# A change to a kernel

A Trainium2 kernel in raw Bass. Each change is traced through the code before it is run; then its result is given, and at the end why.

## The inputs

From the reference program:

~~~python
D_MODEL = 1024
BATCH = 1
SEQ = 256
DEPTH = 2
HEAD_DIM = 64
ATTN_HEADS = 8
ATTN_WIDTH = ATTN_HEADS * HEAD_DIM
GLA_HEADS = 4
GLA_DK = 64
GLA_DV = 128
GLA_K_WIDTH = GLA_HEADS * GLA_DK
GLA_V_WIDTH = GLA_HEADS * GLA_DV
GLA_GATE_RANK = 16
GLA_TAU = 16.0
GLA_CHUNK = 64
MIX_WIDTH = ATTN_WIDTH + GLA_V_WIDTH
IN_WIDTH = 3 * ATTN_WIDTH + 2 * GLA_K_WIDTH + 2 * GLA_V_WIDTH + GLA_GATE_RANK
D_FF = -(-8 * D_MODEL // (3 * 256)) * 256
ROPE_THETA = 500000.0
ROPE_DIM = HEAD_DIM // 4
DILATED_PATTERNS = ((128, 1), (512, 4), (2048, 16))
N_PATTERNS = len(DILATED_PATTERNS)
N_KEYS = DILATED_PATTERNS[0][0] // DILATED_PATTERNS[0][1] + 1
Q_BLOCK = 128
RMS_EPS = 1e-6
F32 = jnp.float32
DEPTH_2 = 1
N_HEADS_FOX = 8
N_HEADS_MOBA = 8
FOX_WIDTH = N_HEADS_FOX * HEAD_DIM
MOBA_WIDTH = N_HEADS_MOBA * HEAD_DIM
MIX_WIDTH_2 = FOX_WIDTH + MOBA_WIDTH
IN_WIDTH_2 = 3 * FOX_WIDTH + 3 * MOBA_WIDTH + N_HEADS_FOX
MOBA_BLOCK = 256
MOBA_TOPK = 3
MOBA_Q_CHUNK = 64
TOP_K = 4
def setup_inputs(seed=0):
    out = dict(first_inputs(seed))
    for name, value in second_inputs(seed + 1).items():
        if name != "x":
            out[name + "_2"] = value
    return out
def setup_inputs(seed=0):
    import zlib
    import numpy as np
    out = dict(_drawn_inputs(seed))
    spreads = {}
    factors = {'b_ada_2': 4.525,
     'g_pre_mix_2': 6.004,
     'g_post_mix_2': 5.861,
     'b_forget_2': 8.0,
     'rel_bias_2': 3.91,
     'g_pre_ffn_2': 2.726,
     'g_post_ffn_2': 8.0,
     'b_router_2': 6.478,
     'b_gate_up_2': 8.0,
     'b_down_2': 52.876}
    for name, (base, spread) in spreads.items():
        noise = np.random.default_rng([zlib.crc32(name.encode()), seed]).standard_normal(out[name].shape)
        drawn = base * np.exp(spread * noise) if base else spread * noise
        out[name] = jnp.asarray(drawn.astype(out[name].dtype))
    for name, factor in factors.items():
        out[name] = (out[name] * factor).astype(out[name].dtype)
    return out
~~~

## The kernel

This version passes the check below. Parts that the changes do not touch are left out, as marked.

~~~python
# ... lines 1 to 3 stand in the diff
from concourse import mybir
P = 128
S = 256
T = S // P
D = 1024
KD = D // P
L = 2
HD = 64
AH = 8
# ... lines 13 to 19 left out
NE, TOPK = 32, 4
SLOTS = 64
PARTS = S // SLOTS
FIRST = 1
MIXED = -(-(NE + FIRST * (PARTS - 1)) // 2)
SAME = S * TOPK // (SLOTS + 1)
LEAD = (NE - SAME) // 2
LEADS = 3, LEAD - 1
# ... lines 28 to 33 stand in the diff
ROPE = 16
THETA = 500000.0
BUCKETS, MAXDIST = 32, 128
ALIGN = 32
BANK = 512
SLOT = 4096
DENSE_SLOTS = 3
# ... lines 41 to 43 left out
DN_BLOCKS = 3
# ... lines 45 to 50 left out
ADA_STEPS = 3 * D // ADA_W * KD
# ... lines 52 to 61 left out
for _name, _n in (("ident", P), ("before", P), ("before_pair", P), ("iota", LISTED), ("over", 1), ("upto_full", 1),
# ... lines 63 to 70 left out
def constants():
    c = {k: np.zeros((P, b - a), np.float32) for k, (a, b) in CONST.items()}
    i = np.arange(P)
    c["ident"][i, i] = 1
    half = ROPE // 2
    for h in range(0, P, HD):
        for d in range(half):
            c["rotate"][h + d + half, h + d] = -1
            c["rotate"][h + d, h + d + half] = 1
    c["upto"][:] = i[:, None] <= i[None, :]
    c["before"][:] = i[:, None] < i[None, :]
    c["flip"][i, P - 1 - i] = 1
    inv = np.float32(THETA) ** (-(np.arange(half, dtype=np.float32) * np.float32(2)) / np.float32(ROPE))
# ... lines 84 to 110 left out
    part, e, never = i // NE, i % NE, 4.0 * S
# ... lines 112 to 114 left out
    order = part // 2 * NE + e
# ... lines 116 to 119 left out
    for h in range(2):
        c["bias_to"][i // NE % 2 == h, h * SLOTS:(h + 1) * SLOTS] = 1
# ... lines 122 to 124 left out
PER = dict(
# ... lines 126 to 132 left out
    gla_diff=LEVELS, gla_abs=LEVELS, gla_decay=LEVELS, gla_qe=LEVELS, gla_ke=LEVELS,
    gla_scores=LEVELS + 1, gla_merged=LEVELS + 1, gla_done=1, gla_square=1, zeros_set=1,
    mix_done=OUT_CHUNKS + 1, dn_done=DN_CHUNKS + 1, gu_done=GU_CHUNKS, silu_done=GU_CHUNKS, act_done=GU_CHUNKS,
    ht_coarse=2, ht_fine=2 + T, w_coarse=len(IN_SPLIT) + 1 + GU_CHUNKS + DN_CHUNKS,
    w_fine=len(IN_SPLIT) + 1 + GU_CHUNKS + DN_CHUNKS, hidden_t=GU_CHUNKS,
    hidden_coarse=GU_CHUNKS, hidden_fine=GU_CHUNKS,
    c_silu=1, ada_used=ADA_STEPS, ada_mod=2, ada_rows=1, ada_cols=1,
# ... lines 140 to 146 stand in the diff
EARLY, DEALT = (2, 1), (5, 3, 3, 2, 3, 2, 2, 1)
assert sum(EARLY) + DEALT[0] == KD and sum(DEALT[1:4]) == KD and sum(DEALT[4:]) == KD
MIX_AT, MIX_TILE = (1, OUT_CHUNKS + 1), (OUT_CHUNKS, OUT_CHUNKS + 1)
DN_TAIL = DN_CHUNKS - 2
DN_AT, DN_TILE = [n + 1 + (n >= DN_TAIL) for n in range(DN_CHUNKS)], (DN_TAIL + 1, DN_CHUNKS + 1)
PRE_MIX, ATTN, GLA, POST_MIX, PRE_FFN, POST_FFN = range(6)
IN_ORDER_2 = (0, 1, 2, 3, 5, 4)
USED_2 = [("q_proj", L, 1), ("k_proj", L, 1), ("v_proj", L, 1), ("q_proj", L, 2), ("v_proj", L, 2)]
EXPERT_SLOT, SPARE_SLOT = (0, 1, 3, 4, 2, 5), (RING, RING + 1)
EXPERT_SLOTS = RING + len(SPARE_SLOT)
FIRST_UP, FIRST_DOWN = ((3, 4, 2, 5), (0, 1, 3, 4)), ((SPARE_SLOT[0], 2), (SPARE_SLOT[1], 5))
FIRST_LOADS = [sum(s == n for pair in FIRST_UP + FIRST_DOWN for s in pair) for n in range(EXPERT_SLOTS)]
EXPERT_RING = (0, 1, 3, 4, SPARE_SLOT[0], 2, SPARE_SLOT[1], 5)
def expert_slots():
    at, filled, groups, plan = 0, list(FIRST_LOADS), [[0] * EXPERT_SLOTS for _ in LEADS], {}
    def take(slots):
        out = []
        for s in slots:
# ... lines 165 to 167 left out
    for m in range(1, LEAD + 1):
        if m in LEADS:
            slots = [EXPERT_RING[(at + n) % EXPERT_SLOTS] for n in range(CHUNKS_SAME)]
            plan["single", LEADS.index(m)] = [(s, filled[s], tuple(g[s] for g in groups)) for s in slots]
            for s in slots:
# ... lines 173 to 175 left out
        plan["mixed", m] = take([EXPERT_RING[(at + n % ring) % EXPERT_SLOTS] for n in range(CHUNKS_MIXED)])
        at += CHUNKS_MIXED
    return plan
EXPERT_PLAN = expert_slots()
# ... lines 180 to 189 left out
def program(nc, A, const, out):
    ctx = ExitStack()
    with ctx:
# ... lines 193 to 198 left out
        def pb(name):
            return ctx.enter_context(nc.psum_tensor(name, [P, 2, BANK], F32))
        X = sb("X", [P, T, D])
        XN = sb("XN", [P, T, D])
# ... lines 203 to 213 left out
        POSTG = sb("POSTG", [P, 2, D])
# ... lines 215 to 220 left out
        eps, half = sb("eps", [P, 8]), sb("half", [P, 8])
# ... lines 222 to 225 left out
        PA, PB, PC, PD = (pb(n) for n in ("PA", "PB", "PC", "PD"))
# ... lines 227 to 229 left out
        ident = k_("ident")
# ... lines 231 to 234 left out
        gl = lambda a, n: gla[:, a:a + n]
        V = [ar(5120, AW), gl(6656, AW)]
        GKT = gl(0, 512).rearrange("p (a s) -> p a s", a=2)
        GQ, GB, DIFF, EDEC = (gl(1024 + 512 * n, 512).rearrange("p (a s) -> p a s", a=2) for n in range(4))
        LA = EDEC
        QE = gl(3072, 1024).rearrange("p (u a s) -> p u a s", u=2, a=2)
        KE = ring[:, 5, 1024:2048].rearrange("p (u a s) -> p u a s", u=2, a=2)
        GV, GRS = (gl(4096 + 1024 * n, 1024).rearrange("p (t n) -> p t n", t=T) for n in (0, 1))
        MERGED = ring[:, 5, 0:T * GH * P].rearrange("p (t h n) -> p t h n", t=T, h=GH)
        ACROSS = gl(6144, 512).rearrange("p (h n) -> p h n", h=GH)
# ... lines 245 to 249 left out
        INC_LAYER = [half_rows(ring_r[:, 5, 2 * D:3 * D]), ACTC[:, 4 * D // S:5 * D // S, :]]
        INC_BLOCK = [ACTC[:, 2 * D // S:3 * D // S, :], ACTC[:, 4 * D // S:5 * D // S, :]]
        GROWS = ring[0:NROWS, RING - 1, 0:P]
        OUTC, OUTF = ACTC[:, KD:2 * KD, :], ACTF[:, 0:KD, :]
        SG = gl(FB * S, 2 * P * T).rearrange("p (t n) -> p t n", t=T)
        HID = gl(FB * S + 2 * P * T, 4 * P * T).rearrange("p (u t n) -> p u t n", u=2, t=T)
        ADAB = prob[:, :, :].rearrange("p a n -> p (a n)").rearrange("p (u n) -> p u n", u=ADA_BUFFERS)
        ASUM = ring[:, 5, 0:3 * D]
        JUNK = [gl(FB * S, D), prob[:, :, :].rearrange("p a n -> p (a n)")[:, 0:D]]
        MINMAX, SUM, RSUM = (soft[:, n, :] for n in range(3))
        QF, KF, VF = (ar(0, 1024).rearrange("p (b s) -> p b s", s=S), ar(1024, 1024).rearrange("p (b s) -> p b s", s=S),
                      [ar(3072 + AW * t, AW) for t in range(T)])
        r5 = lambda a, n: ring[:, 5, a:a + n]
        GATES = [r5(3 * D, D), r5(2 * D, D)]
        QB, KB, VB = (r5(0, 1024).rearrange("p (b s) -> p b s", s=S), r5(1024, 1024).rearrange("p (b s) -> p b s", s=S),
                      [r5(3072 + AW * t, AW) for t in range(T)])
        BIAS_B = gl(0, AH * 3 * P).rearrange("p (h n) -> p h n", h=AH)
        BIAS_F = gl(AH * 3 * P, AH * 3 * P).rearrange("p (h n) -> p h n", h=AH)
        FLIPPED = BIAS_F
        ADAROWS = gl(0, 2 * D)
        WF = sb("WF", [P, KD, AH])
        WR = sb("WR", [P, KD, NE])
        REL = sb("REL", [BUCKETS + 1, AH])
        DIST = gla[0:AH, 2 * D:2 * D + 2 * S]
# ... lines 274 to 277 left out
        brow = sb("brow", [P, NE + AH])
        LF = sb("LF", [P, 3, T, AH])
        ROWS = XN[:, :, :].rearrange("p t (c r i) -> p t c r i", r=UP_ROWS, i=P)
# ... lines 281 to 283 left out
        YP = POSTG[:, 0, :]
        WT = ar(0, S)
        SELG = ar(256, S).rearrange("p (t e n) -> p t e n", t=T, e=2)
        WG = ar(512, S).rearrange("p (t e n) -> p t e n", t=T, e=2)
        arena_slot = ar(FB * S - SLOT, SLOT)
        expert_slot = [ring[:, s, :] for s in range(RING)] + [consts_slot[:, :], arena_slot]
        BIASES = gl(0, D)
# ... lines 291 to 297 stand in the diff
        RK = gl(6432, T * P).rearrange("p (t n) -> p t n", t=T)
        GATE = gl(6688, T * P).rearrange("p (t n) -> p t n", t=T)
        PERM = gl(6944, LISTED)
        FLAGS, PLACES = gl(7016, 2), gl(7018, 4)
        NPAIRS, FIRST_FULL = gl(7120, 3), gl(7124, 2)
        PAIRF = gl(7024, MIXED)
        OTHER = gl(7048, LISTED)
        LISTS = 4 + LISTED
        rt = gl(4 * D, T * (5 * NE + 32 + P)).rearrange("p (t n) -> p t n", t=T)
        LOG = lambda t: rt[:, t, 0:NE]
        HOT = lambda t: rt[:, t, NE:5 * NE].rearrange("p (j e) -> p j e", j=TOPK)
        TOP = lambda t: rt[:, t, 5 * NE:5 * NE + 8]
        TOPF = lambda t: rt[:, t, 5 * NE + 8:5 * NE + 8 + TOPK]
        PROBS = lambda t: rt[:, t, 5 * NE + 16:5 * NE + 16 + TOPK]
        TSUM = lambda t, n: rt[:, t, 5 * NE + 24 + n:5 * NE + 25 + n]
        MASK = lambda t: rt[:, t, 5 * NE + 32:5 * NE + 32 + P]
# ... lines 314 to 316 left out
        S_ = {}
# ... lines 318 to 320 left out
        for name in (*PER, *PERG, "chunk_used"):
# ... lines 322 to 324 left out
        (rel_ready, small_loaded, dist_done, dist_copied, dist_stored, flipped_loaded, flipped_done, bias_b_ready,
# ... lines 326 to 328 left out
         items_ready, gated_rows, bias_coarse, bias_chosen) = (sem(n) for n in (
# ... lines 330 to 333 left out
             "parted_t zeroed_parted perm_ready items_done items_ready gated_rows bias_coarse bias_chosen").split())
        wfull = [sem(f"weights_loaded_{s}") for s in range(DENSE_SLOTS)]
        afull = [sem(f"ada_loaded_{s}") for s in range(ADA_BUFFERS)]
        ident_loaded, const_loaded, x_loaded, gains_loaded, narrow_loaded = (
            sem(n) for n in ("ident_loaded", "const_loaded", "x_loaded", "gains_loaded", "narrow_loaded"))
# ... lines 339 to 343 left out
        def pair_(name, G, k):
            return S_[name], G * PERG[name] + k
# ... lines 346 to 353 left out
        def split(l, k):
            width = SLOT
            if k < OUT:
                i, to = (IN_SPLIT_2 if l is L else IN_SPLIT)[k], DENSE_SLOTS + k % 2
            elif k == OUT:
                i, to = IN_CHUNKS + OUT_CHUNKS - 1, DENSE_SLOTS + 1
            else:
                n = k - GU
                i, to = IN_CHUNKS + OUT_CHUNKS + n, DENSE_SLOTS + n % 2
                if k >= DN:
                    width = min(DN_BLOCKS, FB - DN_BLOCKS * (k - DN)) * D
# ... lines 365 to 367 left out
        def gate_up_bank(i):
            return PC if i == 0 else (PD, PA)[i % 2]
        def st(row, ev, a, b):
            return stat[:, row, 8 * ev + a:8 * ev + b]
        def attention(h):
            n = h % AH
            q, k, val, bias, pair = (QF, KF, VF, BIAS_F, PC) if h < AH else (QB, KB, VB, BIAS_B, PB)
# ... lines 375 to 398 left out
        def _(sp):
# ... lines 400 to 443 left out
            def used(n):
# ... lines 445 to 460 left out
            def load_mixed(m, others, behind):
                G, start = m + others, m * CHUNKS_MIXED + others * CHUNKS_SAME
                slots = [s for s, _, _ in EXPERT_PLAN["mixed", m if isinstance(m, int) else LEAD]]
# ... lines 464 to 472 left out
            def load_one(h, lead, group):
                G, start = h + lead, lead * CHUNKS_MIXED + h * CHUNKS_SAME
                slots = [s for s, _, _ in EXPERT_PLAN["single", group]]
# ... lines 476 to 497 left out
        def _(pool):
            steps = [0]
            def inverse_rms(l, ev, a, b, squares, ready):
# ... lines 501 to 505 left out
                nc.gpsimd.tensor_tensor(st(2, ev, a, b), st(1, ev, a, b), half[:, a:b], ALU.pow).then_inc(ready, 1)
# ... lines 507 to 512 left out
            nc.gpsimd.memset(half[:, :], -0.5).then_inc(filled, 1)
# ... lines 514 to 518 left out
            with pool.Fori(0, L) as l:
# ... lines 520 to 539 left out
                pool.dma_start(POSTG[:, 0, :], row("mix_post_norm").broadcast_to((P, D))).then_inc(S_["post_gains"], 16)
                pool.dma_start(POSTG[:, 1, :], row("ffn_post_norm").broadcast_to((P, D))).then_inc(S_["post_gains"], 16)
# ... lines 542 to 553 left out
            pool.dma_start(WF[:, :, :], A["w_in_2"][0, :, IN_CHUNKS * BANK:].rearrange("(c p) n -> p c n", p=P)) \
                .then_inc(narrow_loaded, 16)
            pool.dma_start(WR[:, :, :], A["w_router_2"][0].rearrange("(c p) n -> p c n", p=P)).then_inc(narrow_loaded, 16)
            steps[0] = T
            for n in range(2):
                pool.dma_start(ADAROWS[:, n * D:(n + 1) * D], A["b_ada_2"][0:1, (3 * n + 2) * D:(3 * n + 3) * D]
                               .broadcast_to((P, D))).then_inc(ada_rows_loaded, 16)
            pool.dma_start(POSTG[:, 0, :], A["g_post_mix_2"].broadcast_to((P, D))).then_inc(gates_loaded, 16)
            pool.dma_start(POSTG[:, 1, :], A["g_post_ffn_2"].broadcast_to((P, D))).then_inc(gates_loaded, 16)
# ... lines 563 to 576 left out
            pool.dma_start(BD, A["b_down_2"][0]).then_inc(narrow_loaded, 16)
            norms(L, 1, POST_FFN, None)
        @block.scalar
        def _(act):
# ... lines 581 to 587 left out
            def square(src, t, ev, done):
                A_(JUNK[t], src, ACT.Square, scale=D ** -0.5, accum_out=st(0, ev, t, t + 1)).then_inc(S_[done], 1)
# ... lines 590 to 607 left out
            def fill_ht(l, n, halves=range(2)):
                for half in halves:
                    act.wait_ge(*upto(("transposed_a", "transposed_b")[half], l, n + 1))
# ... lines 611 to 623 left out
            def coarse(l, k):
# ... lines 625 to 631 left out
                A_(to, w, ACT.Copy).then_inc(S_["w_coarse"], 1)
# ... lines 633 to 650 left out
            def decay(l, n):
# ... lines 652 to 657 left out
                A_(EDEC[:, :, :], DIFF[:, :, :], ACT.Exp, scale=-1.0 / TAU).then_inc(S_["gla_decay"], 1)
# ... lines 659 to 662 left out
            act.dma_start(brow[:, 0:NE], A["b_router_2"].broadcast_to((P, NE))).then_inc(small_loaded, 16)
            act.dma_start(brow[:, NE:NE + AH], A["b_forget_2"].broadcast_to((P, AH))).then_inc(small_loaded, 16)
            with act.Fori(0, L) as l:
# ... lines 666 to 669 left out
                A_(QRAW.rearrange("p b s -> p (b s)"), banks(PC), ACT.Copy).then_inc(S_["q_raw"], 1)
# ... lines 671 to 676 left out
                A_(KRAW.rearrange("p b s -> p (b s)"), banks(PA), ACT.Copy).then_inc(S_["k_raw"], 1)
                act.wait_ge(*upto("gv_proj", l, 1))
                A_(GV[:, 0, :], PC[:, 0, :], ACT.Copy).then_inc(S_["gv_ready"], 1)
# ... lines 680 to 684 left out
                A_(DIFF[:, :, :], DIFF[:, :, :], ACT.Exp, scale=-1.0).then_inc(S_["z_step"], 1)
                act.wait_ge(*upto("z_step", l, 2))
                A_(DIFF[:, :, :], DIFF[:, :, :], ACT.Ln, bias=1.0).then_inc(S_["z_step"], 1)
# ... lines 688 to 691 left out
                A_(GKT.rearrange("p a s -> p (a s)"), PB[:, 1, :], ACT.Copy).then_inc(S_["gqk_ready"], 1)
                for h in range(AH):
# ... lines 694 to 700 left out
                    A_(prob[:, 2 + h % 2, :], PA[:, 0, 0:3 * P], ACT.Copy).then_inc(S_["probs_ready"], 1)
                    if h == 0:
                        act.wait_ge(*upto("gv_proj", l, 2))
                        A_(GV[:, 1, :], PA[:, 1, :], ACT.Copy).then_inc(S_["gv_ready"], 1)
                    if h == 3:
                        act.wait_ge(*upto("gr_proj", l, 1))
                        A_(GRS[:, 0, :], PA[:, 1, :], ACT.Copy).then_inc(S_["gr_ready"], 1)
# ... lines 708 to 716 left out
                A_(ar(1024, 1024), banks(PD), ACT.Square, scale=GDV ** -0.5).then_inc(S_["gla_square"], 1)
# ... lines 718 to 740 left out
                A_(modc[:, bass.ds(l, 1), :], PC[:, 0:1, 0:2 * KD], ACT.Copy).then_inc(S_["ada_cols"], 1)
# ... lines 742 to 744 left out
            def take(pair, done, n, q, k, val):
                if q is not None:
                    act.wait_ge(*upto("q_proj", L, n))
                    A_(q.rearrange("p b s -> p (b s)"), banks(pair), ACT.Copy, scale=-SCALE).then_inc(S_["q_ready"], 1)
                elif k is not None:
                    act.wait_ge(*upto("k_proj", L, n))
                    A_(k.rearrange("p b s -> p (b s)"), banks(pair), ACT.Copy).then_inc(S_["k_ready"], 1)
                else:
                    act.wait_ge(*upto("v_proj", L, n))
                    for t in range(T):
                        last = A_(val[t], pair[:, t, :], ACT.Copy)
                    last.then_inc(S_["v_ready"], 1)
            def take_flipped(n):
                act.wait_ge(flipped_done, n + 1)
                act.wait_ge(gates_biased, 1)
                A_(BIAS_B.rearrange("p h n -> p (h n)")[:, n * D:(n + 1) * D], banks(PD), ACT.Copy).then_inc(bias_b_ready, 1)
            take(PC, "q_proj", 1, QF, None, None)
# ... lines 762 to 764 left out
            A_(LF[:, 1], LF[:, 1], ACT.Exp, scale=-1.0).then_inc(forget_step, 1)
            act.wait_ge(forget_step, 2)
            A_(LF[:, 1], LF[:, 1], ACT.Ln, bias=1.0).then_inc(forget_step, 1)
            act.wait_ge(dist_done, 1)
            A_(DIST, PD[0:AH, 0, :], ACT.Copy).then_inc(dist_copied, 1)
            take(PA, "k_proj", 1, None, KF, None)
            take_flipped(0)
            take(PC, "v_proj", 1, None, None, VF)
# ... lines 773 to 777 left out
            take(PC, "v_proj", 2, None, None, VB)
            def take_half(b):
                act.wait_ge(*upto("k_proj", L, 2 + b))
                A_(KB[:, 2 * b:2 * b + 2, :].rearrange("p b s -> p (b s)"), PA[:, b, :], ACT.Copy).then_inc(S_["k_ready"], 1)
# ... lines 782 to 787 left out
            for h in range(2 * AH):
# ... lines 789 to 793 left out
                A_(prob[:, 2 + h % 2, :], PA[:, h % 2, 0:3 * P], ACT.Copy).then_inc(S_["probs_ready"], 1)
# ... lines 795 to 797 left out
            for t in range(T):
                act.wait_ge(*upto(("transposed_a", "transposed_b")[t], L, 4))
                A_(ROWS[:, t], banks((PC, PD)[t]).rearrange("p (c i r) -> p c r i", i=P, r=UP_ROWS), ACT.Copy)                     .then_inc(S_["ht_act"], 1)
            act.wait_ge(top_ready, 1)
            for t in range(T):
                last = A_(PROBS(t), TOP(t)[:, 0:TOPK], ACT.Exp, bias=TSUM(t, 0), accum_out=TSUM(t, 1))
            last.then_inc(top_exp, 1)
            act.wait_ge(*upto("ht_act", L, 4 + 2 * T))
            for t in range(T):
                last = A_(banks((PC, PD)[t]).rearrange("p (c n) -> p c n", n=P), times(ident, 1, KD), ACT.Copy, scale=0.0)
            last.then_inc(zeroed_parted, 1)
            act.wait_ge(parted_t, 1)
            A_(PARTED.rearrange("p u s -> p (u s)"), PB[:, 1, :], ACT.Copy).then_inc(zeroed_parted, 1)
# ... lines 811 to 832 stand in the diff
        @block.vector
        def _(dve):
            v = nc.vector
            steps = [0]
            def then(l, ins):
                ins.then_inc(S_["dve_step"], 1)
                steps[0] += 1
# ... lines 840 to 843 left out
            def fill_rows(l, t):
                dve.wait_ge(*upto(("transposed_a", "transposed_b")[t], l, 3))
                for c in range(KD // 2, KD):
                    rows, src = slice(t * P, (t + 1) * P), (PA, PB)[t][:, 1, (c - KD // 2) * P:(c - KD // 2 + 1) * P]
                    if l is not L:
                        last = v.tensor_scalar(HTC[:, c, rows], src, GC[:, 2 * KD + c:2 * KD + c + 1], None, ALU.mult)
                    else:
                        last = v.tensor_scalar(HT[:, c, rows], src, cols[:, 2, c:c + 1], cols[:, 3, c:c + 1], ALU.mult, ALU.add)
                last.then_inc(S_["ht_dve"], 1)
            def fill_fine(l, t):
                dve.wait_ge(*upto("ht_dve", l, 4 + t + 1))
                dve.wait_ge(*upto("ht_act", l, 4 + t + 1))
                for c in range(KD):
                    at = slice((c % 4) * P, (c % 4 + 1) * P)
                    last = v.scalar_tensor_tensor(HTF[:, t, c, :], (PA, PB)[t][:, c // 4, at],
                                                  GC[:, 2 * KD + c:2 * KD + c + 1], HTC[:, c, t * P:(t + 1) * P],
                                                  ALU.mult, ALU.subtract)
                last.then_inc(S_["ht_fine"], 1)
            def residual(l, n, post, pre):
                for t in range(T):
                    if t == 0 and l is not L:
                        dve.wait_ge(*upto("post_gains", l, 32))
                    dve.wait_ge(*upto("sq_post", l, T * n + t + 1))
                    then(l, v.tensor_tensor(XN[:, t, :], banks((PC, PD)[t]), POSTG[:, n, :], ALU.mult))
# ... lines 868 to 871 left out
                    v.scalar_tensor_tensor(X[:, t, :], XN[:, t, :], st(2, post, t, t + 1), X[:, t, :], ALU.mult, ALU.add) \
                        .then_inc(S_["x_ready"], 1)
                    if behind and l is not L:
                        fill_fine(l, t - 1)
                    if pre is not None:
                        normed(l, n + 1, pre, t)
            def fill_ht(l, n, halves=range(2)):
                for half in halves:
                    dve.wait_ge(*upto(("transposed_a", "transposed_b")[half], l, n + 1))
                    if half == 0 and l is not L:
                        dve.wait_ge(*upto("gains_ready", l, 1))
                    for b in range(2):
                        c, src = 4 * half + 2 + b, (PA, PB)[half][:, 1, b * S:(b + 1) * S]
                        if l is not L:
# ... lines 886 to 889 left out
                        else:
                            last = v.tensor_scalar(HT[:, c, :], src, cols[:, n, c:c + 1], cols[:, n + 1, c:c + 1],
                                                   ALU.mult, ALU.add)
                    last.then_inc(S_["ht_dve"], 1)
            def rows_fine(l, n, rest, parts):
                dve.wait_ge(*upto("ht_coarse", l, n + 1))
                for half, rounding in enumerate(parts):
                    rows = slice(half * KD // len(parts), (half + 1) * KD // len(parts))
                    last = v.tensor_tensor(rest[:, rows, :], HT[:, rows, :], rounding, ALU.subtract)
                last.then_inc(S_["ht_fine"], 1)
            def fine(l, k):
                _, w, rest, rounding = split(l, k)
                dve.wait_ge(*upto("w_coarse", l, k + 1))
                v.tensor_tensor(rest, w, rounding, ALU.subtract).then_inc(S_["w_fine"], 1)
# ... lines 904 to 914 left out
            def hidden_fine(l, i):
                dve.wait_ge(*upto("hidden_coarse", l, i + 1))
                two = slice(2 * i, 2 * i + 2)
                v.tensor_tensor(ACTF[:, two, :].rearrange("p f s -> p (f s)"), PB[:, i % 2, :], ACTC[:, two, :].rearrange("p f s -> p (f s)"),
                                ALU.subtract).then_inc(S_["hidden_fine"], 1)
            def rope(l, raw, rot, cos, sin, tmp, add, ready):
# ... lines 921 to 928 left out
                add().then_inc(S_[ready], 1)
# ... lines 930 to 983 left out
            v.tensor_copy(gain_all[:, :], PD[:, 0, 0:NROWS]).then_inc(gains_kept, 1)
# ... lines 985 to 988 left out
            with dve.Fori(0, L) as l:
# ... lines 990 to 1028 left out
                attended(0, PC, 0).then_inc(S_["attn_out"], 1)
# ... lines 1030 to 1035 left out
                v.tensor_reduce(st(0, GLA, 0, T * GH), ar(1024, 1024).rearrange("p (g n) -> p g n", n=GDV), X_AXIS,
                                ALU.add).then_inc(S_["sq_gla"], 1)
# ... lines 1038 to 1070 left out
                v.tensor_copy(ring[:, 5, bass.ds(3 * D - l * D, D)], banks(PA)).then_inc(S_["ada_rows"], 1)
# ... lines 1072 to 1101 left out
            v.tensor_tensor(LF[:, 0], PB[:, 0, 0:T * AH].rearrange("p (t h) -> p t h", t=T),
                            times(brow[:, NE:NE + AH], 1, T), ALU.add).then_inc(forget_in, 1)
            dve.wait_ge(forget_step, 3)
            then(L, v.tensor_scalar(LF[:, 0], LF[:, 0], 0.0, None, ALU.min))
            v.tensor_tensor(LF[:, 0], LF[:, 0], LF[:, 1], ALU.subtract).then_inc(log_forget, 1)
# ... lines 1107 to 1136 left out
            def select(G, slot_of, gate_of):
# ... lines 1138 to 1140 left out
                last.then_inc(S_["selected"], 1)
                dve.wait_ge(*pair_("selected", G, 1))
                for t in range(T):
                    last = v.tensor_tensor(WG[:, t], SELG[:, t], times(gate_of(t), 2, SLOTS), ALU.mult)
                last.then_inc(S_["sel_ready"], 1)
# ... lines 1146 to 1166 left out
            for t in range(T):
                last = v.tensor_copy(MASK(t)[:, NE:P].rearrange("p (r e) -> p r e", e=NE), times(MASK(t)[:, 0:NE], 1, PARTS - 1))
            last.then_inc(mask_ready, 1)
            def flags():
                dve.wait_ge(mask_ready, 1)
                dve.wait_ge(router_counts, 2)
                count = PA[:, 0, 2 * NE:2 * NE + 1]
# ... lines 1174 to 1176 left out
                for t in range(T):
                    last = v.scalar_tensor_tensor(RK[:, t, 0:NE], PA[:, 0, t * NE:(t + 1) * NE], 1.0, MASK(t)[:, 0:NE], ALU.add, ALU.mult)
                then(L, last)
                for t in range(T):
                    for r in range(1, PARTS):
                        last = v.tensor_scalar(RK[:, t, r * NE:(r + 1) * NE], RK[:, t, 0:NE], float(-r * SLOTS), None, ALU.add)
# ... lines 1183 to 1192 left out
            for t in range(T):
                last = v.tensor_tensor(HOT(t), HOT(t), times(PROBS(t), 2, NE), ALU.mult)
            then(L, last)
            for t in range(T):
                last = v.tensor_reduce(GATE[:, t, 0:NE], HOT(t).rearrange("p j e -> p e j"), X_AXIS, ALU.add)
            then(L, last)
            for t in range(T):
                last = v.tensor_copy(GATE[:, t, NE:P].rearrange("p (r e) -> p r e", e=NE), times(GATE[:, t, 0:NE], 1, PARTS - 1))
# ... lines 1201 to 1204 left out
            v.tensor_tensor(PLACES[:, 1:2], PLACES[:, 1:2], k_("odd"), ALU.add)
            then(L, v.tensor_scalar(PAIRF[:, 1:SAME], k_("iota")[:, 1:SAME], 4.0, PLACES[:, 3:4], ALU.mult, ALU.is_lt))
            then(L, v.tensor_reduce(NPAIRS[:, 1:2], PAIRF[:, 0:SAME], X_AXIS, ALU.add))
            v.tensor_scalar(FIRST_FULL[:, 0:1], NPAIRS[:, 1:2], 2.0, None, ALU.mult)
            v.tensor_scalar(FIRST_FULL[:, 1:2], NPAIRS[:, 1:2], 2.0, 2.0 * LEADS[0], ALU.mult, ALU.add)
            then(L, v.tensor_scalar(OTHER[:, 4:5], PLACES[:, 3:4], 0.5, NPAIRS[:, 1:2], ALU.mult, ALU.subtract))
# ... lines 1211 to 1215 left out
            v.tensor_tensor(PLACES[:, 1:2], PLACES[:, 1:2], OTHER[:, 2:3], ALU.add)
            then(L, v.tensor_tensor(PLACES[:, 0:1], PLACES[:, 0:1], OTHER[:, 0:1], ALU.add))
            then(L, v.tensor_tensor(PLACES[:, 0:1], PLACES[:, 0:1], OTHER[:, 3:4], ALU.add))
            v.tensor_scalar(PERM, k_("iota"), PLACES[:, 0:1], FLAGS[:, 0:1], ALU.is_equal, ALU.mult)
            then(L, v.tensor_scalar(OTHER, k_("iota"), PLACES[:, 1:2], FLAGS[:, 1:2], ALU.is_equal, ALU.mult))
            v.tensor_tensor(PERM, PERM, OTHER, ALU.add).then_inc(perm_ready, 1)
            then(L, v.tensor_scalar(PAIRF, k_("pairs"), PLACES[:, 2:3], None, ALU.is_lt))
            then(L, v.tensor_reduce(NPAIRS[:, 0:1], PAIRF, X_AXIS, ALU.add))
# ... lines 1224 to 1229 left out
            def take_rows(G):
                dve.wait_ge(*pair_("gathered", G, 2))
                v.tensor_copy(XT[:, KD // 2:KD, :].rearrange("p c n -> p (c n)"), PB[:, 1, :]).then_inc(S_["xt_dve"], 1)
            dve.wait_ge(items_ready, 1)
            select(0, lambda t: SLOT_OF[:, t, 0:2], lambda t: GATE_OF[:, t, 0:2])
            mixed, same, late = pair_counts(dve)
            def select_biases(G):
                for x in range(2):
# ... lines 1238 to 1259 stand in the diff
                        select(G + 1, lambda t: SLOT_OF[:, t, bass.ds(2 * G + 2, 2)], lambda t: GATE_OF[:, t, bass.ds(2 * G + 2, 2)])
                take_rows(G + 1)
                dve.wait_ge(S_["chunk_used"], used)
                v.tensor_copy(YP[:, BANK:D], PB[:, 0, :]).then_inc(S_["yp_dve"], 1)
                select_biases(G + 1)
            with dve.Fori(0, LEADS[0]) as m:
                items_pair(m, m * CHUNKS_MIXED + CHUNKS_MIXED)
            with dve.Fori(0, same) as h:
                items_pair(h + LEADS[0], h * CHUNKS_SAME + (LEADS[0] * CHUNKS_MIXED + CHUNKS_SAME))
            with dve.Fori(*LEADS) as m:
                items_pair(m + same, m * CHUNKS_MIXED + same * CHUNKS_SAME + CHUNKS_MIXED)
            with dve.Fori(0, late) as h:
                items_pair(h + same + LEADS[1], (h + same) * CHUNKS_SAME + (LEADS[1] * CHUNKS_MIXED + CHUNKS_SAME))
            with dve.Fori(LEADS[1], mixed) as m:
                items_pair(m + same + late, m * CHUNKS_MIXED + (same + late) * CHUNKS_SAME + CHUNKS_MIXED)
            residual(L, 1, POST_FFN, None)
        @block.tensor
        def _(pe):
            mm = nc.tensor.matmul
            def keep_busy(bank, n):
                for _ in range(n):
                    mm(bank[:, 0:S], ident, K[:, 0:S], start=True, stop=True)
# ... lines 1282 to 1292 left out
            def transpose(t, c):
                pair, b = (PA, c) if c < KD // 2 else (PB, c - KD // 2)
                return nc.tensor.transpose(pair[:, b // 2, (b % 2) * S + t * P:(b % 2) * S + (t + 1) * P],
                                           XN[:, t, c * P:(c + 1) * P], ident)
            def transpose_mixed(l, half):
                if half == 0 and l is not L:
                    pe.wait_ge(*upto("gr_ready", l, 2))
                pe.wait_ge(*upto("mixed_ready", l, half + 1))
                for t in range(T):
                    for c in range(half * KD // 2, (half + 1) * KD // 2):
                        last = transpose(t, c)
                last.then_inc(S_[("transposed_a", "transposed_b")[half]], 1)
            def transpose_rows(l, t):
                pe.wait_ge(*upto("pre_ready", l, T + t + 1))
                for c in range(KD):
                    last = nc.tensor.transpose((PA, PB)[t][:, c // 4, (c % 4) * P:(c % 4 + 1) * P],
                                               XN[:, t, c * P:(c + 1) * P], ident)
# ... lines 1310 to 1314 left out
            def project_t(l, i, pair, done, blocks=range(4)):
                w = weights(l, i)
                w = w.rearrange("p (c n) -> p c n", n=BANK)
                for b in blocks:
# ... lines 1319 to 1440 left out
            nc.tensor.transpose(PD[:, 0, 0:NROWS], GROWS, ident[0:NROWS, 0:NROWS]).then_inc(gains_t, 1)
            pe.wait_ge(filled, 2)
            with pe.Fori(0, L) as l:
# ... lines 1444 to 1520 left out
                tail, one, both = DN_BLOCKS * DN_TAIL, ((0,), (1,)), range(T)
# ... lines 1522 to 1567 left out
            pe.wait_ge(narrow_loaded, 32)
# ... lines 1569 to 1574 left out
            mm(PD[0:AH, 0, :], REL[:, :], k_("bucket", BUCKETS + 1), start=True, stop=True).then_inc(dist_done, 1)
# ... lines 1576 to 1583 left out
            project_split(L, 0, PC, "v_proj")
# ... lines 1585 to 1589 left out
            project_split(L, 1, PC, "v_proj")
            pe.wait_ge(bias_b_ready, 3)
            pe.wait_ge(forget_cum, 1)
            for h in range(AH):
                row = (PD, PB)[h // 4][:, h % 4 // 2, (h % 2) * S:(h % 2 + 1) * S]
# ... lines 1595 to 1618 left out
            for t in range(T):
# ... lines 1620 to 1624 left out
                for c in range(KD):
                    last = mm(PA[:, 0, t * NE:(t + 1) * NE], HT[:, c, t * P:(t + 1) * P], WR[:, c, :], start=c == 0,
# ... lines 1627 to 1629 left out
            for t in range(T):
                for c in range(KD):
                    last = nc.tensor.transpose(banks((PC, PD)[t])[:, c * P:(c + 1) * P], HT[:, c, t * P:(t + 1) * P], ident)
# ... lines 1633 to 1635 left out
            mm(PA[:, 0, 0:NE], k_("before"), MASK(0)[:, 0:NE], start=True, stop=True)
            mm(PA[:, 0, NE:2 * NE], ones[:, :], MASK(0)[:, 0:NE], start=True, stop=False)
            mm(PA[:, 0, NE:2 * NE], k_("before"), MASK(1)[:, 0:NE], start=False, stop=True)
            for t in range(T):
                last = mm(PA[:, 0, 2 * NE:2 * NE + 1], MASK(t), ones[:, 0:1], start=t == 0, stop=t == T - 1)
            last.then_inc(router_counts, 1)
            pe.wait_ge(flags_ready, 1)
            mm(PB[:, 0, 0:1], k_("before"), FLAGS[:, 0:1], start=True, stop=True)
            mm(PB[:, 0, 1:2], k_("before_pair"), FLAGS[:, 1:2], start=True, stop=True)
            mm(PB[:, 0, 2:4], ones[:, :], FLAGS, start=True, stop=True).then_inc(router_counts, 1)
            pe.wait_ge(routed, 1)
            keep_busy(PA[:, 1, :], 3)
            pe.wait_ge(gated_rows, 1)
            for t in range(T):
# ... lines 1650 to 1663 stand in the diff
            pe.wait_ge(zeroed_parted, 2)
            pe.wait_ge(perm_ready, 1)
            for u in range(2):
                for t in range(T):
                    mm(PB[:, 0, LISTS + (T * u + t) * LISTED:LISTS + (T * u + t + 1) * LISTED], PARTED[:, u, t * P:(t + 1) * P], PERM,
                       start=True, stop=True)
            mm(PB[:, 0, 4:4 + LISTED], k_("expert").broadcast_to((P, P)), PERM, start=True, stop=True).then_inc(items_done, 1)
            def gate_up_chunk(x, k, slot, loaded):
                pe.wait_ge(efull[slot], loaded)
                for c in (2 * k, 2 * k + 1):
                    for u in range(2):
                        for h in range(2):
                            at = (c % 2) * 2 * D + (2 * u + h) * BANK
                            last = mm((PA, PB)[x][h * SLOTS:(h + 1) * SLOTS, u, :], XT[:, c, x * SLOTS:(x + 1) * SLOTS],
                                      expert_slot[slot][:, at:at + BANK], start=c == 0, stop=c == KD - 1)
                return last
            def gate_up_bias(G, x):
                pe.wait_ge(bias_chosen, G * 2 + x + 1)
                for u in range(2):
# ... lines 1683 to 1688 stand in the diff
                        pe.wait_ge(*pair_("wt_ready", G, 1))
# ... lines 1690 to 1695 stand in the diff
                    for x in range(2):
                        if k == 0 and x == 1:
                            pe.wait_ge(*pair_("wt_ready", G, 1))
                        last = gate_up_chunk(x, k, slots[k], loaded[k])
                        if k == 3 and x == 0:
# ... lines 1701 to 1707 stand in the diff
                                  expert_slot[slots[q][x]][:, j * D + n * BANK:j * D + (n + 1) * BANK],
# ... lines 1709 to 1714 stand in the diff
                        for j in range(4):
                            for n in range(2):
                                last = product(q, j, n)
                    else:
                        for n in range(2):
                            for j in range(4):
# ... lines 1721 to 1733 stand in the diff
                for t in range(T):
# ... lines 1735 to 1744 stand in the diff
                    pe.wait_ge(*pair_(("yp_act", "yp_dve")[n], G, 1))
                    for t in range(T):
                        last = mm((PC, PD)[t][:, n, :], WT[:, t * P:(t + 1) * P], YP[:, n * BANK:(n + 1) * BANK], start=False,
                                  stop=True, skip_group_check=True)
                        if n == 1:
# ... lines 1750 to 1761 stand in the diff
                    if single:
                        value = value + count * 16
                return value
# ... lines 1765 to 1789 stand in the diff
                mixed_pair(m, same, (same,))
            with pe.Fori(0, late) as h:
                same_pair(h, same + LEADS[1], 1, (same,))
            for m in range(LEADS[1], LEAD):
                mixed_pair(m, same + late, (same, late))
            with pe.Fori(LEAD, mixed) as m:
                mixed_pair(m, same + late, (same, late))
# ... lines 1797 to 1800 left out
def kernel(**inputs):
    import concourse.bacc as bacc
    from concourse.bass_utils import run_bass_kernel_spmd
# ... lines 1804 to 1811 left out
    out = nc.dram_tensor("out", (1, S, D), F32, kind="ExternalOutput").ap()
    program(nc, A, const, out)
    return run_bass_kernel_spmd(nc, [arrays], core_ids=[0]).results[0]["out"]
~~~

## The check

Each version is built for the chip and then run in the instruction-level simulator with its race detector on. The run must end, and the outputs must be finite and agree with the reference within bounds. A version can fail by a data race, a semaphore race, a deadlock, NaN or inf, wrong values, a read of memory that it has not written, or a refusal by the build. The simulator fills memory that was never written with NaN and refuses most reads of bytes that still belong to an earlier tile.

## Change 1, to the kernel above

~~~diff
--- before.py
+++ after.py
@@ -1,3 +1,4 @@
+import math
 from contextlib import ExitStack
 import concourse.bass as bass
 import numpy as np
@@ -28,6 +29,7 @@
 LISTED = 2 * (MIXED + SAME + 1)
 UP_ROWS, DOWN_ROWS = 2, 4
 LIMIT, ALPHA = 7.0, 1.702
+SIG_LIMIT = 1 / (1 + math.exp(-ALPHA * LIMIT))
 EPS = 1e-6
 SCALE = HD ** -0.5
 OFF = 1e30
@@ -140,7 +142,7 @@
     dve_step=12, pool_step=2 + 4 * T,
 )
 PERG = dict(
-    sel_ready=1, selected=1, gathered=2, xt_act=1, xt_dve=1, wt_t=1, wt_ready=1, gu_ready=2, gu_drained=2, clipped=2,
+    sel_ready=1, selected=1, gathered=2, xt_act=1, xt_dve=1, wt_t=1, wt_ready=1, gu_ready=2, gu_drained=2,
     sig_ready=2, gated=2, actv_ready=2, act_t=2, att_ready=2, dn_half=1, yp_act=1, yp_dve=1, combined=T,
 )
 CHUNKS_MIXED, CHUNKS_SAME = 12, 6
@@ -291,7 +293,7 @@
         BIAS = ACTF[:, D // S:2 * D // S, :].rearrange("p f s -> p (f s)")
         BIAS_OF = [ACTF[:, 2 * D // S + n, 0:P] for n in (0, 1)]
         EXPERT_OF = ar(5 * S, LISTED)
-        XG, XL, SIG, ACTV = (gl(4 * D + BANK * n, BANK) for n in range(4))
+        XL, GATED, SIG, ACTV = (gl(4 * D + BANK * n, BANK) for n in range(4))
         BD = prob[0:NE, 0:3, :].rearrange("p a n -> p (a n)")[:, 0:D]
         PARTED = ar(768, 2 * S).rearrange("p (u s) -> p u s", u=2)
         SLOT_OF, GATE_OF = (gl(6144 + T * LISTED * n, T * LISTED).rearrange("p (t n) -> p t n", t=T) for n in (0, 1))
@@ -811,22 +813,24 @@
             def take_rows(G):
                 act.wait_ge(*pair_("gathered", G, 1))
                 A_(XT[:, 0:KD // 2, :].rearrange("p c n -> p (c n)"), PA[:, 1, :], ACT.Copy).then_inc(S_["xt_act"], 1)
+            take_rows(0)
             act.wait_ge(biases_loaded, 16 * PARTS)
-            A_(BIAS, BIASES, ACT.Copy).then_inc(bias_coarse, 1)
-            take_rows(0)
+            A_(BIAS[:, 0:BANK], BIASES[:, 0:BANK], ACT.Copy)
+            A_(BIAS[:, BANK:D], BIASES[:, BANK:D], ACT.Identity, bias=1.0).then_inc(bias_coarse, 1)
             mixed, same, late = pair_counts(act)
             with act.Fori(0, mixed + same + late) as G:
                 act.wait_ge(*pair_("wt_t", G, 1))
                 A_(WT, PB[:, 1, 0:S], ACT.Copy).then_inc(S_["wt_ready"], 1)
                 for x in range(2):
-                    act.wait_ge(*pair_("clipped", G, x + 1))
-                    A_(SIG, XG, ACT.Sigmoid, scale=ALPHA).then_inc(S_["sig_ready"], 1)
-                for x in range(2):
+                    act.wait_ge(*pair_("gu_ready", G, x + 1))
+                    if x:
+                        act.wait_ge(*pair_("actv_ready", G, 1))
+                    A_(SIG, (PA, PB)[x][:, 0, :], ACT.Sigmoid, scale=ALPHA).then_inc(S_["sig_ready"], 1)
+                    if x:
+                        take_rows(G + 1)
                     act.wait_ge(*pair_("act_t", G, x + 1))
                     A_(ATT[x], (PA, PB)[x][:, 0, :].rearrange("p (j h n) -> p j h n", j=4, n=SLOTS), ACT.Copy) \
                         .then_inc(S_["att_ready"], 1)
-                    if x == 0:
-                        take_rows(G + 1)
                 act.wait_ge(*pair_("dn_half", G, 1))
                 A_(YP[:, 0:BANK], PA[:, 0, :], ACT.Copy).then_inc(S_["yp_act"], 1)
             norms(L, 1, [pair_("combined", mixed + same + late, t + 1) for t in range(T)], POST_FFN, None)
@@ -1238,22 +1242,22 @@
                     v.scalar_tensor_tensor(BIAS_OF[x], k_("expert").broadcast_to((P, P)), EXPERT_OF[:, bass.ds(2 * G + x, 1)], k_("bias_to"),
                                            ALU.is_equal, ALU.mult).then_inc(bias_chosen, 1)
             half = slice(P // 2, P)
+            take_rows(0)
             dve.wait_ge(bias_coarse, 1)
-            v.tensor_tensor(BIAS[half, :], BIASES[half, :], BIAS[half, :], ALU.subtract)
+            v.tensor_tensor(BIAS[half, 0:BANK], BIASES[half, 0:BANK], BIAS[half, 0:BANK], ALU.subtract)
+            v.scalar_tensor_tensor(BIAS[half, BANK:D], BIASES[half, BANK:D], 1.0, BIAS[half, BANK:D], ALU.add, ALU.subtract)
             select_biases(0)
-            take_rows(0)
             def items_pair(G, used):
                 for x in range(2):
                     dve.wait_ge(*pair_("gu_ready", G, x + 1))
-                    v.tensor_scalar(XG, (PA, PB)[x][:, 0, :], LIMIT, None, ALU.min).then_inc(S_["clipped"], 1)
-                    v.tensor_scalar(XL, (PA, PB)[x][:, 1, :], -LIMIT, LIMIT, ALU.max, ALU.min).then_inc(S_["gu_drained"], 1)
+                    v.tensor_scalar(XL, (PA, PB)[x][:, 1, :], 1 - LIMIT, 1 + LIMIT, ALU.max, ALU.min).then_inc(S_["gu_drained"], 1)
                     dve.wait_ge(*pair_("gu_drained", G, x + 1))
-                    v.scalar_tensor_tensor(XL, XL, 1.0, XG, ALU.add, ALU.mult).then_inc(S_["gated"], 1)
+                    v.scalar_tensor_tensor(GATED, (PA, PB)[x][:, 0, :], LIMIT, XL, ALU.min, ALU.mult).then_inc(S_["gated"], 1)
                     dve.wait_ge(*pair_("sig_ready", G, x + 1))
                     dve.wait_ge(*pair_("gated", G, x + 1))
                     if x:
                         dve.wait_ge(*pair_("act_t", G, 1))
-                    v.tensor_tensor(ACTV, XL, SIG, ALU.mult).then_inc(S_["actv_ready"], 1)
+                    v.scalar_tensor_tensor(ACTV, SIG, SIG_LIMIT, GATED, ALU.min, ALU.mult).then_inc(S_["actv_ready"], 1)
                     dve.wait_ge(*pair_("actv_ready", G, x + 1))
                     if x == 0:
                         dve.wait_ge(*pair_("wt_t", G, 1))
@@ -1650,14 +1654,13 @@
                 nc.tensor.transpose(PB[:, 1, t * P:(t + 1) * P], RK[:, t, :], ident)
                 last = nc.tensor.transpose(PB[:, 1, S + t * P:S + (t + 1) * P], GATE[:, t, :], ident)
             last.then_inc(parted_t, 1)
-            def gather(G, halves):
-                pe.wait_ge(*pair_("sel_ready", G, 1))
-                for q in halves:
-                    for c in range(KD // 2):
-                        d = KD // 2 * q + c
-                        for t in range(T):
-                            last = mm((PA, PB)[q][:, 1, c * P:(c + 1) * P], ROWS[:, t, d // UP_ROWS, d % UP_ROWS, :],
-                                      SELG[:, t].rearrange("p e n -> p (e n)"), start=t == 0, stop=t == T - 1)
+            def gather(q, blocks=range(KD // 2)):
+                for c in blocks:
+                    d = KD // 2 * q + c
+                    for t in range(T):
+                        last = mm((PA, PB)[q][:, 1, c * P:(c + 1) * P], ROWS[:, t, d // UP_ROWS, d % UP_ROWS, :],
+                                  SELG[:, t].rearrange("p e n -> p (e n)"), start=t == 0, stop=t == T - 1)
+                if c == KD // 2 - 1:
                     last.then_inc(S_["gathered"], 1)
             pe.wait_ge(*upto("ht_act", L, 4 + 2 * T))
             keep_busy(PA[:, 1, :], 4)
@@ -1683,6 +1686,12 @@
                     last = mm((PA, PB)[x][:, u, :], BIAS_OF[x], BIAS[:, u * BANK:(u + 1) * BANK], start=False,
                               stop=True, skip_group_check=True)
                 last.then_inc(S_["gu_ready"], 1)
+            def transpose_gated(G, x):
+                pe.wait_ge(*pair_("actv_ready", G, x + 1))
+                for j in range(DOWN_ROWS):
+                    last = nc.tensor.transpose((PA, PB)[x][:, 0, j * P:(j + 1) * P],
+                                               ACTV.rearrange("a (p r) -> a r p", r=DOWN_ROWS)[:, j, :], ident)
+                last.then_inc(S_["act_t"], 1)
             def two_experts(G, slots, loaded):
                 for x in range(2):
                     if x == 1:
@@ -1690,6 +1699,8 @@
                     for k in range(4):
                         last = gate_up_chunk(x, k, slots[4 * x + k], loaded[4 * x + k])
                         last.then_inc(S_["chunk_used"], 1)
+                        if x == 1 and k == 1:
+                            transpose_gated(G, 0)
                     gate_up_bias(G, x)
             def one_expert(G, slots, loaded):
                 for k in range(4):
@@ -1701,7 +1712,8 @@
                             gate_up_bias(G, 0)
                     last.then_inc(S_["chunk_used"], 1)
                 gate_up_bias(G, 1)
-            def down(slots, loaded, *used):
+                transpose_gated(G, 0)
+            def down(slots, loaded, used, between=None):
                 def product(q, j, n):
                     for x in range(2):
                         last = mm((PA, PB)[n][x * SLOTS:(x + 1) * SLOTS, 0, :], ATT[x][:, j, q, :],
@@ -1709,6 +1721,8 @@
                                   start=q + j == 0, stop=q + j == 4)
                     return last
                 for q in range(2):
+                    if q and between is not None:
+                        between()
                     for x in range(2):
                         pe.wait_ge(efull[slots[q][x]], loaded[q][x])
                     if q == 0:
@@ -1721,13 +1735,7 @@
                                 last = product(q, j, n)
                             if n == 0:
                                 last.then_inc(S_["dn_half"], 1)
-                    last.then_inc(*used[q])
-            def transpose_gated(G, x):
-                pe.wait_ge(*pair_("actv_ready", G, x + 1))
-                for j in range(DOWN_ROWS):
-                    last = nc.tensor.transpose((PA, PB)[x][:, 0, j * P:(j + 1) * P],
-                                               ACTV.rearrange("a (p r) -> a r p", r=DOWN_ROWS)[:, j, :], ident)
-                last.then_inc(S_["act_t"], 1)
+                    last.then_inc(S_["chunk_used"], used)
             def items_pair(G, gate_ups, ups, downs):
                 pe.wait_ge(*pair_("xt_act", G, 1))
                 pe.wait_ge(*pair_("xt_dve", G, 1))
@@ -1735,10 +1743,12 @@
                     last = nc.tensor.transpose(PB[:, 1, t * P:(t + 1) * P], WG[:, t].rearrange("p e n -> p (e n)"), ident)
                 last.then_inc(S_["wt_t"], 1)
                 gate_ups(G, *ups)
-                transpose_gated(G, 0)
-                gather(G + 1, (0,))
+                pe.wait_ge(*pair_("sel_ready", G + 1, 1))
+                gather(0)
+                pe.wait_ge(*pair_("gu_drained", G, 2))
+                gather(1, range(1))
                 transpose_gated(G, 1)
-                gather(G + 1, (1,))
+                gather(1, range(1, KD // 2))
                 pe.wait_ge(*pair_("att_ready", G, 2))
                 down(*downs)
                 for n in range(2):
@@ -1750,12 +1760,14 @@
                             last.then_inc(S_["combined"], 1)
             pe.wait_ge(zeroed_parted, 1)
             keep_busy(PA[:, 1, :], 4)
-            gather(0, range(2))
+            pe.wait_ge(*pair_("sel_ready", 0, 1))
+            gather(0)
+            gather(1)
             def first_pair():
-                up, used = FIRST_UP[0] + FIRST_UP[1], S_["chunk_used"]
+                up = FIRST_UP[0] + FIRST_UP[1]
                 ups = (up, [16 * up[:n + 1].count(s) for n, s in enumerate(up)])
                 downs = [[16 * FIRST_LOADS[s] for s in pair] for pair in FIRST_DOWN]
-                items_pair(0, two_experts, ups, (FIRST_DOWN, downs, (used, 2), (used, 2)))
+                items_pair(0, two_experts, ups, (FIRST_DOWN, downs, 2))
             def loaded(chunk, fills, counts):
                 value = 16 * chunk[1] + fills
                 for single, count in zip(chunk[2], counts):
@@ -1765,25 +1777,26 @@
             def down_pairs(slots, values, x_of):
                 return ([[slots[4 + q]] * 2 for q in range(2)], [[values[4 + q]] * 2 for q in range(2)]) if x_of == 1 else \
                     ([slots[8 + 2 * q:10 + 2 * q] for q in range(2)], [values[8 + 2 * q:10 + 2 * q] for q in range(2)])
-            def mixed_pair(m, others, counts):
-                used, tail = S_["chunk_used"], not isinstance(m, int)
+            def mixed_pair(m, others, counts, between=None):
+                tail = not isinstance(m, int)
                 plan = EXPERT_PLAN["mixed", LEAD if tail else m]
                 fills = (m - LEAD) * 32 if tail else 0
                 slots, values = [s for s, _, _ in plan], [loaded(chunk, fills, counts) for chunk in plan]
-                items_pair(m + others, two_experts, (slots, values), (*down_pairs(slots, values, 2), (used, 2), (used, 2)))
+                items_pair(m + others, two_experts, (slots, values), (*down_pairs(slots, values, 2), 2, between))
             mixed, same, late = pair_counts(pe)
             def same_pair(h, before, group, counts):
-                used, plan = S_["chunk_used"], EXPERT_PLAN["single", group]
+                plan = EXPERT_PLAN["single", group]
                 slots, values = [s for s, _, _ in plan], [loaded(chunk, h * 16 + 16, counts) for chunk in plan]
-                items_pair(h + before, one_expert, (slots, values), (*down_pairs(slots, values, 1), (used, 1), (used, 1)))
+                items_pair(h + before, one_expert, (slots, values), (*down_pairs(slots, values, 1), 1))
             first_pair()
+            def down_biases():
+                pe.wait_ge(narrow_loaded, 48)
+                for t in range(T):
+                    for n in range(2):
+                        mm((PC, PD)[t][:, n, :], PARTED[0:NE, 1, t * P:(t + 1) * P], BD[:, n * BANK:(n + 1) * BANK], start=False,
+                           stop=True, skip_group_check=True)
             for m in range(1, LEADS[0]):
-                mixed_pair(m, 0, ())
-            pe.wait_ge(narrow_loaded, 48)
-            for t in range(T):
-                for n in range(2):
-                    mm((PC, PD)[t][:, n, :], PARTED[0:NE, 1, t * P:(t + 1) * P], BD[:, n * BANK:(n + 1) * BANK], start=False,
-                       stop=True, skip_group_check=True)
+                mixed_pair(m, 0, (), down_biases if m == 1 else None)
             with pe.Fori(0, same) as h:
                 same_pair(h, LEADS[0], 0, ())
             for m in range(*LEADS):
~~~

### Trace

1. The diff in order:
   - `math` and `SIG_LIMIT` are added, and `clipped` leaves `PERG`.
   - `XG, XL, SIG, ACTV` become `XL, GATED, SIG, ACTV` in the same 4×512 columns.
   - ACT: `take_rows(0)` moves ahead of the bias copy. The linear half of `BIAS` gains 1.0. The sigmoid reads PA/PB bank 0. `take_rows(G + 1)` moves into x=1.
   - DVE: `take_rows(0)` moves forward, the fine bias gets +1, and three operations replace the four gating operations.
   - PE: `gather` is recut and loses its inner wait. `transpose_gated(G, 0)` moves into the gate-up. `down` takes `used, between`. The down biases move into pair 1.

2. Arithmetic.
   - `gate_up_bias` takes `BIAS[:, u * BANK:...]`, so u=1 is the linear bank, the one that receives the +1.
   - `bias_to` selects by part % 2. Parts 0 and 1 hold the coarse value and parts 2 and 3 (partitions 64 to 127) hold the rest: coarse(b+1) + ((b+1) − coarse(b+1)) = b+1.
   - The clip to [1−7, 1+7] = [−6, 8] equals clip(linear, −7, 7) + 1.
   - The gate min(g, 7) stands in `GATED`. Sigmoid is monotone, so min(sig(1.702g), sig(11.914)) is the sigmoid of the clipped gate. The values agree.

3. Operands. `GATED` has one PSUM input and one SBUF input, and the Trainium skill (PSUM page) allows VectorE one PSUM tensor. All operands start at partition 0 or 64, in matching quadrants. `bias=1.0` is already used by the `Ln` calls. `ACT.Identity` is an ordinary function. The last gating buffer ends at 4096+2048 = 6144, where `SLOT_OF` begins, as before. Legal.

4. Is `SIG` overwritten too early? At x=1 ACT waits `actv_ready` at 2G+1, after the x=0 read. At the next pair's x=0, ACT has passed `act_t` 2G+2, which PE raises only after `actv_ready` 2G+2. `XL` at x=1 follows the DVE's own wait on `gated` 2G+1. `GATED` at x=1 follows the wait on `actv_ready` 2G+1. `ACTV` at x=1 waits `act_t` 2G+1. Each hazard has its wait.

5. Is PA bank 0 overwritten before its readers finish? `transpose_gated(G, 0)` waits `actv_ready` 2G+1. That product waited both `sig_ready` (the ACT read of bank 0) and `gated` (the DVE read). While PE is at x=1, k=1 it accumulates in PB, so a transpose in PA clears no bits of an open group. In `one_expert` the transpose comes after the last bias, when both groups are complete. PB follows the same rule with values 2G+2.

6. Bank 1 and the gathers.
   - `gather(0)` writes PA bank 1. PE has passed `transpose_gated(G, 0)`, so the x=0 `XL` read is finished.
   - `gather(1, range(1))` writes PB bank 1 after `gu_drained` 2G+2, the x=1 `XL` read. The WT read there ended before `wt_ready`, which PE awaited ahead of x=1.
   - With c = 0, `if c == KD // 2 - 1` is false, so nothing is raised. Blocks 1 to 3 end with c=3 and raise it. Per pair `gathered` rises by exactly 2: at G=0 the opening calls give 1 and 2, and the next give 3 and 4, matching `pair_("gathered", 1, ...)`.

7. `XT` and `SELG`. Both copies of pair G+1 wait for `gathered`, which PE raises after every gate-up matmul of G, so `XT` is no longer read. PE waits `sel_ready` for G+1 before `gather(0)`, and the same PE stream covers both parts of `gather(1)`. `SELG` is rewritten only after the next `wt_t`, behind those gathers.

8. Is there a cycle? For pair 0:
   - PE raises `gu_ready` 1. ACT gives `sig_ready` 1; DVE gives `gu_drained` 1, `gated` 1 and `actv_ready` 1.
   - PE's mid-PB wait passes and `act_t` becomes 1. ACT copies ATT[0].
   - DVE selects G+1 after `wt_t` 1, already raised. PE finishes PB and `gu_ready` becomes 2.
   - ACT runs the second sigmoid. PE's `gather(0)` needs only `sel_ready`. ACT takes rows; PE waits `gu_drained` 2 and `actv_ready` 2, which need neither gather.
   
   A middle pair has the same edges. `one_expert` only moves the first transpose after `gu_ready` 2, and ACT waits `act_t` 1 before `gu_ready` 2, which closes. The last pair gathers one beyond, as the old code did.

9. The opening. ACT `take_rows(0)` needs `gathered` 1, which needs `sel_ready` from `select(0)`, ahead of everything moved. DVE `take_rows(0)` needs no `bias_coarse`. PE reaches `bias_chosen` 1 only in the gate-up, after both. No cycle. The fine bias writes are followed on DVE by the increments of `select_biases(0)`.

10. `down`. Tuples have three or four members: first 2, same 1, mixed 2 with `between`. `chunk_used` rises 8+4 = 12 for mixed and 4+2 = 6 for same, agreeing with `CHUNKS_MIXED, CHUNKS_SAME`. `down_biases` runs once, at m=1 between q=0 and q=1. It adds to PC/PD with `start=False`, while the open groups are in PA/PB bank 0. `narrow_loaded` 48 is awaited more than one pair earlier than before. The waits ahead of the BD load are left out. `PARTED` (columns 768 to 1279) lies clear of the arena slot, which starts at 1536.

11. Do ACT and DVE meet in a PSUM bank? `A_(SIG, (PA, PB)[x][:, 0, :], ...)` waits `gu_ready`. The DVE `GATED` operation reads the same bank after its own `gu_drained`, and no semaphore orders the two reads. The Trainium skill (PSUM page) says that two engines in one bank × quadrant collide, reads against reads included. By the engine-cost formulas, the sigmoid takes about (172+512)/1.2 ≈ 570 ns. DVE first spends about (120+512)/0.96 ≈ 658 ns in bank 1. From a common start the bank-0 reads therefore do not overlap; at x=1 the DVE may be later still, after its select. This is separation by timing, not by a wait. Neither read changes data, so as a memory race there is no conflicting write; as a strict bank rule it stays exposed.

12. Weighing. Values, counts, cycles and write hazards close. The riskiest new access is the shared bank-0 read. Its later overwrite is closed by `pe.wait_ge(*pair_("actv_ready", G, x + 1))`, but the two reads have no mutual order. If this pair is rejected, the failure is a bank conflict; the unseen BD wait is the lesser doubt. The forecast is a pass with that reservation.

Verdict before the run: it passes the check (chance of passing: 68 in 100).

### Result

The version failed with a data race.

~~~text
PsumBankConflict: PSUM bank conflict (core 0): DVE READ(PA) and the earlier Activation READ(PA) both use PSUM bank 0, partitions 0-31, and nothing orders them: the earlier instruction is Activation instruction #377 and engine DVE is only synchronized with Activation instructions through #375.
Prior Instruction I-2743 : ACT Activation wait:S[gu_ready]>=R[Activation_tmp_2740] out=[dt.float32@gla_set+5120:[[7168, 128], [1, 512]]] in=[dt.float32@PA_set:[[1024, 128], [1, 512]], 0, 1.702, 0] func=ActivationFunctionType.Sigmoid  update:S[sig_ready]++1
Current Instruction I-3919 : DVE TensorScalarPtr wait:S[gu_drained]>=R[DVE_tmp_3914] out=[dt.float32@gla_set+4608:[[7168, 128], [1, 512]]] in=[dt.float32@PA_set:[[1024, 128], [1, 512]], 7, dt.float32@gla_set+4096:[[7168, 128], [1, 512]]] op0=AluOpType.min reverse0=False op1=AluOpType.mult reverse1=False apply_transpose=False is_tensor_scalar_addr=False is_scalar_tensor_tensor=True is_tensor_tensor_scan=False negate_second_output=False  update:S[gated]++1
~~~

## Trying a fix

Step 11 found this: Activation #377 is the `SIG` sigmoid on PA bank 0, and the `GATED` read waits only for `gu_drained`, so DVE knows Activation through #375. The product must wait `sig_ready` first; the shared loop line also mends PB at x=1.

~~~diff
--- before.py
+++ after.py
@@ -1253,6 +1253,6 @@
                     v.tensor_scalar(XL, (PA, PB)[x][:, 1, :], 1 - LIMIT, 1 + LIMIT, ALU.max, ALU.min).then_inc(S_["gu_drained"], 1)
                     dve.wait_ge(*pair_("gu_drained", G, x + 1))
+                    dve.wait_ge(*pair_("sig_ready", G, x + 1))
                     v.scalar_tensor_tensor(GATED, (PA, PB)[x][:, 0, :], LIMIT, XL, ALU.min, ALU.mult).then_inc(S_["gated"], 1)
-                    dve.wait_ge(*pair_("sig_ready", G, x + 1))
                     dve.wait_ge(*pair_("gated", G, x + 1))
                     if x:
~~~

The bank-0 reads become ordered for both x, and the final product still follows the sigmoid on the same DVE stream. No count changes. The sigmoid needs `gu_ready` and, at x=1, the first `actv_ready`, never the current `gated`, so no cycle arises. The bank-1 reads are ordered through PE. What remains is a fault hidden behind this early stop, such as the earlier `narrow_loaded` wait, whose load stands behind waits in lines left out. Chance of passing: 87 in 100.

The patched version passed the check.

The pass confirms that ordering the product after the sigmoid clears the conflict for both x, and that no second fault stopped this run, the moved `narrow_loaded` wait included; the patched version was not run on a chip. It cures the fault. It gives up the overlap of the `GATED` product with the sigmoid, while the `XL` clip may still run beside it. The rest of the change stays.

## Why change 1 failed

The deciding rule is in the Trainium skill (PSUM page): two engines may not use one bank × quadrant at once, reads against reads included.

Before the change DVE copied the gate to `XG` in SBUF and raised `clipped`; ACT waited for that and read only `XG`.

On a chip that page reports error 1004 and mostly wrong data for colliding readers. Nothing orders these two, so harm is possible; whether they overlap there was not run.

The trace in hindsight. Step 11 found the exact pair and stated that "no semaphore orders the two reads", then set it aside. It relied on about 570 ns against 658 ns, and on "Neither read changes data". Duration estimates order nothing, and the page it cited counts reads against reads as collisions. The printed order of the DVE waits, with `sig_ready` below the `GATED` line, was enough to forecast a failure. Step 12 compounded this by calling the reservation a pass.

Step 5 is right that `actv_ready` protects the later overwrite by PE, but that covers PE against the two readers, not the readers against each other.

Step 3 counted PSUM inputs within one instruction and closed with "Legal", which did not cover a second engine newly reading that bank.

The unseen wait before the BD load in step 10 was not the failure: the patched version leaves `down_biases` as it was and passes.

To carry over. When a change makes a second engine use a PSUM bank, for example by reading it directly instead of an SBUF copy, look for a semaphore, or a chain of them through another engine, that orders the two engines' accesses to that bank and quadrant, even if both only read; estimated durations do not supply that order.
